# A change to a kernel

A Trainium2 kernel in raw Bass. Each change is traced through the code before it is run; then its result is given, and at the end why.

## The inputs

From the reference program:

~~~python
D_MODEL = 1024
BATCH = 1
SEQ = 256
DEPTH = 2
CTX_LEN = 256
GRID_W = 64
HEAD_DIM = 64
D_CONV = 256
CONV_W = 3
H_NA = 6
WIN_R_MAX = 8
WIN_C = 16
H_Q = 6
H_KV = 2
WINDOW = 128
BLK_Q = 128
ROPE_BASE = 10000.0
D_NA = H_NA * HEAD_DIM
D_SW = H_Q * HEAD_DIM
D_KV = H_KV * HEAD_DIM
D_MIX = D_CONV + D_NA + D_SW
N_BRANCH = 3
IN_COLS = 3 * D_CONV + 3 * D_NA + D_SW + 2 * D_KV + N_BRANCH * D_MODEL
N_GROUPS = 4
EXP_PER_GROUP = 8
N_EXPERTS = N_GROUPS * EXP_PER_GROUP
TOP_K = 2
D_EXPERT = 256
MOE_BLK = 256
EPS = 1e-6
NEG_INF = -1e30
kernel_name = "hybrid_conv_natten_swa_hmoe_dit"
_drawn_inputs = setup_inputs
def setup_inputs(seed: int = 0) -> dict:
    key = jax.random.key(seed)
    ks = jax.random.split(key, 26)
    f32 = jnp.float32
    def nrm(k, shape, scale):
        return jax.random.normal(k, shape, f32) * scale
    w_branch = jnp.concatenate([
        nrm(ks[12], (DEPTH, D_CONV, D_MODEL), D_CONV ** -0.5),
        nrm(ks[13], (DEPTH, D_NA, D_MODEL), D_NA ** -0.5),
        nrm(ks[14], (DEPTH, D_SW, D_MODEL), D_SW ** -0.5)], axis=1)
    return {
        "x": nrm(ks[0], (BATCH, SEQ, D_MODEL), 1.0),
        "c": nrm(ks[1], (BATCH, D_MODEL), 1.0),
        "ctx": nrm(ks[2], (BATCH, CTX_LEN, D_MODEL), 1.0),
        "c_ctx": nrm(ks[3], (D_MODEL,), 1.0),
        "w_mod": nrm(ks[4], (DEPTH, D_MODEL, 6 * D_MODEL), 0.5 * D_MODEL ** -0.5),
        "b_mod": nrm(ks[5], (DEPTH, 6 * D_MODEL), 0.02),
        "g_attn": 1.0 + nrm(ks[6], (DEPTH, D_MODEL), 0.05),
        "g_ffn": 1.0 + nrm(ks[7], (DEPTH, D_MODEL), 0.05),
        "w_in": nrm(ks[8], (DEPTH, D_MODEL, IN_COLS), D_MODEL ** -0.5),
        "conv_w": nrm(ks[9], (DEPTH, CONV_W, D_CONV), CONV_W ** -0.5),
        "rpb": nrm(ks[10], (DEPTH, H_NA, 2 * WIN_R_MAX - 1, 2 * WIN_C - 1), 0.1),
        "sinks": nrm(ks[11], (DEPTH, H_Q), 0.5),
        "w_branch": w_branch,
        "w_o": nrm(ks[15], (DEPTH, D_MODEL, D_MODEL), D_MODEL ** -0.5),
        "w_rg": nrm(ks[16], (DEPTH, D_MODEL, N_GROUPS), D_MODEL ** -0.5),
        "b_rg": nrm(ks[17], (DEPTH, N_GROUPS), 0.01),
        "w_re": nrm(ks[18], (DEPTH, D_MODEL, N_EXPERTS), D_MODEL ** -0.5),
        "b_re": nrm(ks[19], (DEPTH, N_EXPERTS), 0.01),
        "w_e_gate": nrm(ks[20], (DEPTH, N_EXPERTS, D_MODEL, D_EXPERT), D_MODEL ** -0.5),
        "w_e_up": nrm(ks[21], (DEPTH, N_EXPERTS, D_MODEL, D_EXPERT), D_MODEL ** -0.5),
        "w_e_down": nrm(ks[22], (DEPTH, N_EXPERTS, D_EXPERT, D_MODEL), D_EXPERT ** -0.5),
        "g_final": 1.0 + nrm(ks[23], (D_MODEL,), 0.05),
    }
def setup_inputs(seed=0):
    import zlib
    import numpy as np
    out = dict(_drawn_inputs(seed))
    spreads = {}
    factors = {'rpb': 23.741, 'sinks': 40.637, 'b_rg': 28.707, 'b_re': 7.946}
    for name, (base, spread) in spreads.items():
        noise = np.random.default_rng([zlib.crc32(name.encode()), seed]).standard_normal(out[name].shape)
        drawn = base * np.exp(spread * noise) if base else spread * noise
        out[name] = __import__('jax').numpy.asarray(drawn.astype(out[name].dtype))
    for name, factor in factors.items():
        out[name] = (out[name] * factor).astype(out[name].dtype)
    return out
~~~

## The kernel

This version passes the check below. Parts that the changes do not touch are left out, as marked.

~~~python
from contextlib import ExitStack
import numpy as np
import concourse.bass as bass
from concourse import mybir
P = 128
D = 1024
KD = D // P
SEQ, CTX, DEPTH = 256, 256, 2
NTOK = SEQ + CTX
GRID_W, HD, D_CONV, CONV_W = 64, 64, 256, 3
H_NA, WIN_R_MAX, WIN_C = 6, 8, 16
H_Q, H_KV, WINDOW = 6, 2, 128
# ... lines 13 to 28 left out
SCALE = HD ** -0.5
CW = 256
SLOTS = 6
NPAIR = NE // 2
PPI = 4
# ... lines 34 to 40 left out
CAP = 64
# ... lines 42 to 52 left out
AX = mybir.AxisListType
# ... lines 54 to 56 left out
def constants():
# ... lines 58 to 84 left out
    c["iota_q"] = np.tile(np.arange(SEQ), (P, 1))
    c["slot0"] = np.tile(np.arange(NE) * CAP, (P, 1))
    c["thr"] = np.tile(np.arange(1, NBK) * CAP, (P, 1))
# ... lines 88 to 96 stand in the diff
SPARE = [[17, 23, 19], [15, 19, 23, 17, 27, 21, 25, 29]]
SPARE_UP = [[25], [25]]
def weight_stream():
    out = []
    for l in range(DEPTH):
        if l == 0:
            out += [("mod", 0, 4 * sec + j) for _, sec in MODS[:2] for j in range(4)]
        out += [("in", l, c) for c in IN_ORDER]
        out += [("mod", k, 4 * sec + j) for k, sec in MOD_IN[l] for j in range(4)]
# ... lines 106 to 112 stand in the diff
            if p == CHECKED:
                out += down
            if p + 1 < NPAIR:
# ... lines 116 to 125 left out
STREAM = weight_stream()
# ... lines 127 to 180 left out
STEPS = [steps(l) for l in range(DEPTH)]
STEP0 = [0, len(STEPS[0])]
QT = [4, 2]
QN = [q * P for q in QT]
QT0 = [0, 4]
# ... lines 186 to 191 left out
def lin(i, first, per):
    return first if i is None else i * per + first
def program(nc, t, out):
    ctx = ExitStack()
    with ctx:
# ... lines 197 to 202 left out
        def sem(name):
            return ctx.enter_context(nc.semaphore(name))
# ... lines 205 to 207 left out
        at, C = 0, {}
# ... lines 209 to 211 left out
        ident = C["ident"]
        ring = sb("ring", [P, SLOTS, KD * CW])
        X = sb("X", [P, 4, D])
# ... lines 215 to 220 left out
        modr = sb("modr", [P, DEPTH, 6, CW])
# ... lines 222 to 226 left out
        cond32 = sb("cond32", [P, KD, 32])
        w_router = sb("w_router", [P, KD, NR])
        g_rows = sb("g_rows", [P, DEPTH, CW])
        f_mul = sb("f_mul", [P, KD, 2])
        f_add = sb("f_add", [P, KD, 2])
# ... lines 232 to 239 left out
        top_g = sb("top_g", [P, 4, 8])
        idx_g = sb("idx_g", [P, 4, 8], U32)
        top_e = sb("top_e", [P, 4, 8])
        idx_e = sb("idx_e", [P, 4, 8], U32)
        rt = sb("rt", [P, 64])
        slots_f = sb("slots_f", [P, 2, 4])
# ... lines 246 to 254 left out
        htok = arena[:, 12:20, :].rearrange("p (t a) b -> p t (a b)", a=2)
# ... lines 256 to 264 left out
        xeT = [tile(4 * b, 4).rearrange("p (k s) -> p k s", k=KD) for b in range(2)]
        th_hi, th_lo = (h[:, :, :].rearrange("p k n -> p (k n)").rearrange("p (t d) -> p t d", t=4) for h in (h_hi, h_lo))
        sel = [att_r[:, 1320 + 1024 * b:2344 + 1024 * b].rearrange("p (t s) -> p t s", t=4) for b in range(2)]
        sel_one = att[:, 3368:4392].rearrange("p (t s) -> p t s", t=4)
        sel_spill = arena_r[:, 8, 0:4 * CAP].rearrange("p (t s) -> p t s", t=4)
        sel_spill_one = arena[:, 9, 0:4 * CAP].rearrange("p (t s) -> p t s", t=4)
        sel_slot = sb("sel_slot", [P, 2, 4])
# ... lines 272 to 285 left out
        S = [att[:, 1032 * b:1032 * b + 1032].rearrange("p (t c) -> p t c", t=2) for b in range(3)]
# ... lines 287 to 295 left out
        prod = att[:, 256:512].rearrange("p (c t e) -> p c t e", c=2, t=4)
        both = att[:, 512:640].rearrange("p (t e) -> p t e", t=4)
# ... lines 298 to 301 left out
        g8 = att[:, 1280:1312].rearrange("p (t e) -> p t e", t=4)
# ... lines 303 to 305 left out
        banks = ctx.enter_context(nc.psum_tensor("banks", [P, 8, 512], F32))
# ... lines 307 to 315 left out
        f_cols_done = sem("f_cols_done")
        f_col_ready = sem("f_col_ready")
# ... lines 318 to 323 left out
        h_rows = sem("h_rows")
# ... lines 325 to 332 left out
        mod_done = sem("mod_done")
        mod_out = sem("mod_out")
# ... lines 335 to 379 left out
        upd_ready = sem("upd_ready")
# ... lines 381 to 388 left out
        router_exp_in = sem("router_exp_in")
        router_exp = sem("router_exp")
# ... lines 391 to 396 left out
        th_hi_ready = sem("th_hi_ready")
        th_lo_ready = sem("th_lo_ready")
# ... lines 399 to 404 stand in the diff
        e_up_done = sem("e_up_done")
        silu_ready = sem("silu_ready")
# ... lines 407 to 413 left out
        spill_dma = [sem(f"spill_dma{l}") for l in range(DEPTH)]
        spill_out = [sem(f"spill_out{l}") for l in range(DEPTH)]
        spill_step = [sem(f"spill_step{l}") for l in range(DEPTH)]
# ... lines 417 to 436 left out
        def landed(eng, key, i=None):
            j = AT[key]
            eng.wait_ge(loaded[j % SLOTS], lin(i, LOADED[j], 16 * 3 * UNROLL // SLOTS))
# ... lines 440 to 442 left out
        HT_OF = [[(True, True)] * KD, [(k // 2 % 2 == 0, k // 2 % 2 == 1) for k in range(KD)]]
        def hT_count(l, k):
# ... lines 445 to 457 stand in the diff
        def unit_read(u):
            kind, l, c = SPLIT[u // UNITS]
# ... lines 460 to 478 left out
        SUM_BANKS = [slice(0, 3, 2), slice(4, 7, 2), slice(1, 4, 2), slice(5, 8, 2)]
# ... lines 480 to 494 left out
        def load_rev(eng, l, heads=range(H_NA)):
            for r in range(2):
                for h in heads:
                    off = ((l * H_NA + h) * RPB_R + 5 - r) * RPB_C - 48
                    src = bass.AP(t["rpb"].tensor, off, [[1, GRID_W], [RPB_C, 6], [1, GRID_W]])
                    dst = rev[r * GRID_W:(r + 1) * GRID_W, h * 384:(h + 1) * 384]
# ... lines 501 to 506 left out
        def _(sp):
# ... lines 508 to 515 left out
            def load(j, i=None, e=None):
                kind, l, c = STREAM[j]
                dst = chunk(STREAM[j])
# ... lines 519 to 521 left out
                if kind == "mod":
                    sec, j2 = divmod(c, 4)
# ... lines 524 to 553 left out
                elif kind == "wo":
                    src = t["w_o"][l].rearrange("(k p) n -> p k n", p=P)[:, :, c * CW:(c + 1) * CW]
                    sp.dma_start(dst, src).then_inc(done, 16)
                else:
                    name = {"eg": "w_e_gate", "eu": "w_e_up", "ed": "w_e_down"}[kind]
                    w = t[name][l, c] if e is None else t[name][l][bass.ds(e, 1)].rearrange("a r n -> (a r) n")
                    sp.dma_start(ring[:, j % SLOTS, :], w.rearrange("(p k) n -> p (k n)", p=P)).then_inc(done, 16)
            def load_spare(l, b):
                if b == 0:
                    sp.wait_ge(branch_done, 24 * (l + 1))
                elif b == 2 and l:
                    sp.wait_ge(xn_dve, 8)
                    sp.wait_ge(xn_act, 8)
                elif b == 2:
                    sp.wait_ge(upd_ready, 4 * QT[0])
                elif b == 5:
                    sp.wait_ge(col_ready, 4)
                elif b == 6:
                    sp.wait_ge(y_gated, QT0[1])
                    sp.wait_ge(th_lo_ready, QT0[1] + QT[1])
# ... lines 574 to 580 stand in the diff
                    src = t["w_e_down"][l, SPARE[l][b]].rearrange("(p k) n -> p k n", k=2)[:, k, :]
                    sp.dma_start(spares[l][b][k], src).then_inc(landing, 16)
            def load_spare_up(l):
                src = t["w_e_up"][l, SPARE_UP[l][0]].rearrange("(p k) n -> p (k n)", p=P)
                sp.dma_start(spare_up, src).then_inc(spare_up_in, 16)
            def spill(l):
                sp.wait_ge(meta_ready, l + 1)
                n_spill = sp.value_load(meta[0:1, 0:1], min_val=0, max_val=SPILL[l])
                with sp.If(n_spill > 0):
                    with sp.Fori(0, SPILL[l]) as b:
                        with sp.If(b < n_spill):
                            e = sp.value_load(meta[0:1, bass.ds(b + 1, 1)], min_val=0, max_val=NE - 1)
                            sp.wait_ge(spill_step[l], b * 12 + 1)
                            for dst, name in ((spill_gu[0], "w_e_gate"), (spill_gu[1], "w_e_up"),
                                              (spill_d, "w_e_down")):
                                w = t[name][l][bass.ds(e, 1)].rearrange("a r n -> (a r) n")
                                sp.dma_start(dst, w.rearrange("(p k) n -> p (k n)", p=P)).then_inc(spill_dma[l], 16)
# ... lines 598 to 643 left out
        def _(pool):
            seq = [0]
            def link(ins):
                seq[0] += 1
                ins.then_inc(pool_seq, 1)
                pool.wait_ge(pool_seq, seq[0])
# ... lines 650 to 742 left out
            for l in range(DEPTH):
                conv(l)
                rows_out(l, 2)
                if l:
                    pool.wait_ge(y_gated, QT0[1])
# ... lines 748 to 761 left out
        def _(pe):
            mm, turn = nc.tensor.matmul, nc.tensor.transpose
            def mod(l, sec, j2):
# ... lines 765 to 777 stand in the diff
                pe.wait_ge(f_col_ready, 2 * (l + 1))
                for tt in range(QT[l]):
                    pe.wait_ge(f_x_dve, QT0[l] + tt + 1)
                    pe.wait_ge(f_x_act, QT0[l] + tt + 1)
                    s, b = divmod(tt, 2)
                    for k in range(KD):
                        at = (k % 2) * SEQ + b * P
                        rows = htok[:, tt, k * P:(k + 1) * P] if l else htok[:, tt, k::KD]
                        ins = turn(banks[:, k // 2 * 2 + s, at:at + P], rows, ident)
# ... lines 787 to 799 stand in the diff
                for k in range(KD):
                    for j in range(4):
                        ins = mm(banks[32 * j:32 * j + 32, bank, at + 2 * k:at + 2 * k + 2], modr[:, l, sec, k::KD],
                                 ident[:, 32 * j:32 * j + 2], start=True, stop=True)
                ins.then_inc(cols_done, 1)
            def turn_xn(l, tt, ks):
# ... lines 806 to 810 left out
                for k in ks:
                    at = (k % 2) * SEQ + b * P
# ... lines 813 to 839 left out
            def project(l):
                def bank(o):
# ... lines 842 to 922 left out
            def attention(l):
                n = len(STEPS[l])
                for s in range(-1, n + 2):
# ... lines 926 to 934 left out
                    if s % 2 and s + 2 < n:
                        scores(l, s + 1, 1)
# ... lines 937 to 942 stand in the diff
                n = QN[l]
                pe.wait_ge(o_ready, (STEP0[l] + len(STEPS[l])) // 2)
                pe.wait_ge(y_a_ready, 2 * (l + 1))
                def bank(pair, r):
# ... lines 947 to 984 left out
            def route(l):
# ... lines 986 to 995 left out
                for tt in range(QT[l]):
                    for half in range(2):
                        ins = mm(banks[:, 2, tt * NR:(tt + 1) * NR], lgT[half][:, tt * P:(tt + 1) * P], ident[0:NR, 0:NR],
                                 start=half == 0, stop=half == 1)
# ... lines 1000 to 1007 stand in the diff
            def ranks(l):
                pe.wait_ge(pick_ready, l + 1)
                nt = QT[l]
# ... lines 1011 to 1054 left out
                        landed(pe, (kind, l, e), i)
                        ws.append(slot_of((kind, l, e)))
                return ws
# ... lines 1058 to 1064 stand in the diff
                    ins = pick_x(l, sel[n % 2], 2 * q + kk, banks[:, X_BANK + q % 2, kk * SEQ:(kk + 1) * SEQ])
                ins.then_inc(xe_turned, 1)
# ... lines 1067 to 1083 stand in the diff
                    for k in range(KD):
                        ins = mm(banks[:, k, 0:SEQ], th_lo[:, tt, k * P:(k + 1) * P], picked[:, tt, :], start=False, stop=tt == nt - 1)
                        if tt == nt - 1 and k % 2:
                            ins.then_inc(xe_turned, 1)
            def step_gu(l, p, i=None):
                n = E0[l] + p
                ws = pair("eg", l, p, i)
                if n:
# ... lines 1092 to 1097 stand in the diff
                if n:
                    pe.wait_ge(hid_ready, lin(i, n, PPI))
                widen(x, U_BANK, ws).then_inc(e_up_done, 1)
            def step_h(l, p, i=None):
                n = E0[l] + p
                if n:
                    pe.wait_ge(hidT_ready, lin(i, n, PPI))
                pe.wait_ge(hid_ready, lin(i, n + 1, PPI))
# ... lines 1106 to 1131 left out
            def own_sums(l):
                n = E0[l] + NPAIR - 1
                pe.wait_ge(own_t_ready, l + 1)
                for tt in range(QT[l]):
                    at = SUM_BANKS[tt]
# ... lines 1137 to 1188 left out
            def spill(l):
                pe.wait_ge(meta_ready, l + 1)
                n_spill = pe.value_load(meta[0:1, 0:1], min_val=0, max_val=SPILL[l])
                with pe.If(n_spill > 0):
                    pe.wait_ge(y_out, E0[l] + CHECKED)
                    pe.wait_ge(hid_ready, E0[l] + CHECKED + 1)
                    with pe.Fori(0, SPILL[l]) as b:
                        with pe.If(b < n_spill):
                            step = spill_step[l]
                            pe.wait_ge(step, b * 12 + 3)
                            for k in range(KD):
                                at = k % 4 * P
# ... lines 1201 to 1213 left out
            for l in range(DEPTH):
# ... lines 1215 to 1231 left out
                    for tt in range(4):
                        turn_xn(1, tt, range(KD))
                project(l)
# ... lines 1235 to 1259 stand in the diff
            seq = [0]
            fn = nc.scalar.activation
# ... lines 1262 to 1268 left out
            fn(cond_s[:, :, :], cond[:, :, :], ACT.Silu).then_inc(cond_act, 1)
            def root_table():
                fn(stat[:, 16:17], ident[:, 0:1], ACT.Sqrt)
            def ffn_squares(l, c):
                for tt in range(QT[l]):
                    act.wait_ge(x_attn, 4 * QT0[l] + c * QT[l] + tt + 1)
                    at = slice(c * CW, (c + 1) * CW)
                    fn(htok[:, tt, at], X[:, tt, at], ACT.Square, accum_out=sq[:, 4 * tt + c:4 * tt + c + 1]).then_inc(f_sq_done, 1)
            def ffn_norm(l):
# ... lines 1278 to 1290 left out
                for k in range(KD):
                    if HT_OF[l][k][0]:
                        act.wait_ge(h_turned, 2 * N0[m] + k // 2 + 1)
                        fn(hT[k][:, 0:SEQ], banks[:, k // 2 * 2, k % 2 * SEQ:(k % 2 + 1) * SEQ], ACT.Identity,
                           bias=f_add[:, k, 0:1], scale=f_mul[:, k, 0:1]).then_inc(hT_act, 1)
# ... lines 1296 to 1307 left out
            def begin(l):
                key = ("in", l, 0)
                def full(k):
                    act.wait_ge(h_turned, 2 * N0[2 * l] + k // 2 + 1)
                    fn(h_full[k][:, 0:SEQ], banks[:, k // 2 * 2, k % 2 * SEQ:(k % 2 + 1) * SEQ], ACT.Identity, bias=col_add[:, k, 0:1],
                       scale=col_mul[:, k, 0:1]).then_inc(h_full_act, 1)
# ... lines 1314 to 1336 left out
            def project(l):
                begin(l)
                for ch in IN_ORDER:
                    if ch:
                        split_ahead(split_w, ("in", l, ch), ("in", l, IN_NEXT[ch]) if ch in IN_NEXT else None)
                    for o, (what, c, arg) in enumerate(OUTS[l]):
                        if by_act(o) and c == ch:
                            act.wait_ge(proj_done, l * N_OUT + o + 1)
                            dst, n = out_place(l, what, c, arg)
                            fn(dst, banks[:, o % 8, 0:n], ACT.Copy).then_inc(out_act, 1)
            def attention(l):
# ... lines 1348 to 1350 left out
                for s in range(n + 3):
# ... lines 1352 to 1369 left out
                    if s < n:
# ... lines 1371 to 1375 left out
                        fn(S[s % 3][:, :, k0:k0 + CTX], banks[:, 2 * (s % 2) + 1, :].rearrange("p (b k) -> p b k", b=2), ACT.Copy,
                           scale=SCALE).then_inc(s_act, 1)
# ... lines 1378 to 1415 left out
            def route(l):
                nt = QT[l]
                if l:
                    act.wait_ge(wo_done, 4 * (QT0[l] + nt))
                    for tt in range(nt):
                        act.wait_ge(f_x_act, QT0[l] + tt + 1)
                        act.wait_ge(f_x_dve, QT0[l] + tt + 1)
# ... lines 1423 to 1441 stand in the diff
                    act.wait_ge(hid_ready, lin(i, n - 1, PPI))
                act.wait_ge(e_gate_done, lin(i, n + 1, PPI))
                fn(act_g[n % 2], banks[:, G_BANK, 0:DE], ACT.Silu).then_inc(silu_ready, 1)
            def take_y(l, p, i=None):
                n = E0[l] + p
                b = n % 2
                if n >= 2:
                    act.wait_ge(y_stored[b], lin(i, stores(n, b), 16 * PPI // 2))
                act.wait_ge(down_done, lin(i, n + 1, PPI))
                fn(y_sb[b], banks[:, Y_BANK:Y_BANK + 2, :].rearrange("p a b -> p (a b)"), ACT.Copy).then_inc(y_out, 1)
            def take_last(l):
# ... lines 1453 to 1456 left out
                fn(y_sb[b][:, 0:512], banks[:, Y_BANK, :], ACT.Copy).then_inc(y_half_out, 1)
                act.wait_ge(down_done, n + 1)
                fn(y_sb[b][:, 512:D], banks[:, Y_BANK + 1, :], ACT.Copy).then_inc(y_out, 1)
# ... lines 1460 to 1466 stand in the diff
                    if l == 0:
                        take_y(l, p)
# ... lines 1469 to 1547 left out
            for half in range(2):
                at = slice(512 * half, 512 * half + 512)
                act.wait_ge(fin_ready, 2 + half)
                act.dma_start(out[0, P:2 * P, at], htok[:, 1, at]).then_inc(stored, 16)
            act.wait_ge(stored, 48)
        @block.vector
        def _(dve):
            v = nc.vector
            seq = [0]
            def link(ins):
                seq[0] += 1
                ins.then_inc(dve_seq, 1)
                dve.wait_ge(dve_seq, seq[0])
            link(v.memset(cond32[:, :, :], 0.0))
            dve.wait_ge(cond_act, 1)
            for s in range(2):
                v.tensor_copy(cond32[:, :, s], cond_s[:, s, :]).then_inc(cond_ready, 1)
            def mod_add(l, sec):
                n = MOD_AT[(l, sec)]
                if n == 0:
# ... lines 1568 to 1574 stand in the diff
                    ins = v.scalar_tensor_tensor(dst, dst, 1.0, g_rows[:, l, :], ALU.add, ALU.mult)
                ins.then_inc(mod_out, 1)
# ... lines 1577 to 1580 left out
            def scale_x(l, tt):
# ... lines 1582 to 1585 left out
                v.tensor_scalar(xn[tt][:, 0:512], X[:, tt, 0:512], r, None, ALU.mult).then_inc(xn_dve, 1)
            def columns(l, sec):
                bank, at = COL_BANK[(l, sec)]
# ... lines 1589 to 1599 left out
            def begin(l):
                key = ("in", l, 0)
# ... lines 1602 to 1621 left out
            def ffn_norm(l):
                m, nt = 2 * l + 1, QT[l]
                dve.wait_ge(f_sq_done, 4 * (QT0[l] + nt))
                link(v.tensor_reduce(stat[:, 0:nt], sq[:, 0:4 * nt].rearrange("p (t c) -> p t c", c=4), AX.X, ALU.add))
# ... lines 1626 to 1639 stand in the diff
                                              X[:, tt, 0:512].rearrange("p (s k) -> p k s", k=KD), r, None, ALU.mult)
                    else:
                        ins = v.tensor_scalar(htok[:, tt, 0:512], X[:, tt, 0:512], r, None, ALU.mult)
                    ins.then_inc(f_x_dve, 1)
                dve.wait_ge(f_col_ready, 2 * (l + 1))
# ... lines 1645 to 1651 left out
            def rest_rows(l, tiles):
                for tt in tiles:
                    dve.wait_ge(th_hi_ready, QT0[l] + tt + 1)
                    v.tensor_tensor(th_lo[:, tt, :], htok[:, tt, :], th_hi[:, tt, :].bitcast(F32), ALU.subtract).then_inc(th_lo_ready, 1)
# ... lines 1656 to 1660 left out
            def project(l):
                begin(l)
                for ch in IN_ORDER:
                    if ch:
                        split_ahead(split_w, ("in", l, ch), ("in", l, IN_NEXT[ch]) if ch in IN_NEXT else None)
                    for o, (what, c, arg) in enumerate(OUTS[l]):
                        if what in ("chan", "val") and c == ch and not by_act(o):
                            dve.wait_ge(proj_done, l * N_OUT + o + 1)
                            dst, n = out_place(l, what, c, arg)
# ... lines 1670 to 1700 left out
            def attention(l):
# ... lines 1702 to 1704 left out
                for s in range(n + 2):
# ... lines 1706 to 1708 left out
                    if s < n:
# ... lines 1710 to 1724 left out
                        if family == "win":
                            link(v.tensor_copy(buf[:, :, w - 1:w],
                                               sinks_bc[:, h:h + 1].unsqueeze(1).to_broadcast([P, 2, 1])))
                    if s >= 2:
# ... lines 1729 to 1734 stand in the diff
                        if g - 2 >= 2:
                            dve.wait_ge(pv_done, (g - 2) // 2)
                        v.tensor_copy(PT[s % 2][:, 0:k, 0:P], banks[:, 4, 0:k * P].rearrange("p (k q) -> p k q", k=k))\
# ... lines 1738 to 1794 left out
            def residual(l):
                dve.wait_ge(gate_a_in[l], 16 * (2 - l))
                for c in range(4):
                    split_ahead(split_w, ("wo", l, c), ("wo", l, c + 1) if c < 3 else None)
                    for tt in range(QT[l]):
                        r = c * QT[l] + tt
                        dve.wait_ge(wo_done, 4 * QT0[l] + r + 1)
                        if r >= 4:
                            dve.wait_ge(x_attn, 4 * QT0[l] + r - 3)
                        v.tensor_tensor(upd[r % 4], banks[:, r % 8, 0:CW], gate_bc[tt // 2][:, c * CW:(c + 1) * CW],
                                        ALU.mult).then_inc(upd_ready, 1)
            def route(l):
# ... lines 1807 to 1811 left out
                link(v.tensor_tensor(lg[:, 0:nt, :], banks[:, 2, 0:nt * NR].rearrange("p (t n) -> p t n", t=nt),
                                     b_router[:, :].unsqueeze(1).to_broadcast([P, nt, NR]), ALU.add))
                link(v.tensor_copy(g8[:, 0:nt, 0:NG], lg[:, 0:nt, 0:NG]))
                for tt in range(nt):
# ... lines 1816 to 1825 stand in the diff
                link(v.tensor_tensor(oh, C["iota"][:, 0:NG].unsqueeze(1).to_broadcast([P, nt, NG]),
                                     rt[:, 0:nt].unsqueeze(2).to_broadcast([P, nt, NG]), ALU.is_equal))
# ... lines 1828 to 1846 left out
                v.tensor_tensor(rt[:, 12:12 + nt], top_e[:, 0:nt, 1], top_e[:, 0:nt, 0], ALU.subtract)\
                    .then_inc(router_exp_in, 1)
# ... lines 1849 to 1854 stand in the diff
                link(v.tensor_tensor(wts[:, 1, 0:nt], wts[:, 0, 0:nt], rt[:, 16:16 + nt], ALU.mult))
                here = rt[:, 32:32 + 2 * nt].rearrange("p (c t) -> p c t", c=2)
                cut = rt[:, 40:40 + 2 * nt].rearrange("p (c t) -> p c t", c=2)
# ... lines 1858 to 1865 left out
                        ins = v.tensor_scalar(own[c][:, tt, :], C["iota_q"][:, 0:P], last_slot[:, c, tt:tt + 1],
                                              wts[:, c, tt:tt + 1], ALU.is_equal, ALU.mult)
# ... lines 1868 to 1871 left out
                    ins = v.tensor_scalar(one[:, tt, :], C["iota_q"][:, 0:n], sel_slot[:, 1, tt:tt + 1], None, ALU.is_equal)
                return ins
            def either(l, dst, one, n):
                for tt in range(QT[l]):
                    ins = v.scalar_tensor_tensor(dst[:, tt, :], C["iota_q"][:, 0:n], sel_slot[:, 0, tt:tt + 1], one[:, tt, :],
                                                 ALU.is_equal, ALU.add)
                return ins
            def select(l, d, i=None):
# ... lines 1880 to 1886 stand in the diff
                dve.wait_ge(sel_slot_ready, lin(i, n + 1, PPI // 2))
# ... lines 1888 to 1894 stand in the diff
                ge = rt[:, 56:56 + 2 * nt].rearrange("p (c t) -> p c t", c=2)
                def picked(dst, table):
                    link(v.tensor_tensor(prod[:, 0, 0:nt, :], pick[:, 0, 0:nt, :], table, ALU.mult))
                    link(v.tensor_tensor(prod[:, 1, 0:nt, :], pick[:, 1, 0:nt, :], table, ALU.mult))
                    link(v.tensor_reduce(dst, prod[:, :, 0:nt, :], AX.X, ALU.add))
                def small(n):
# ... lines 1901 to 1908 stand in the diff
                    picked(rr, rank[:, 0:nt, :])
                    dve.wait_ge(rank_done, 2 * l + 2)
# ... lines 1911 to 1928 left out
                slots = slots_f[:, :, 0:nt]
# ... lines 1930 to 1936 left out
            def row_list(l):
                for half in range(2):
                    at = slice(half * CAP, half * CAP + CAP)
# ... lines 1940 to 1958 left out
            def take_xT(l, d, q, i=None):
                n = Q0[l] + d
                if q == 0 and n >= 2:
                    dve.wait_ge(e_up_done, lin(i, 2 * n - 2, PPI))
                dve.wait_ge(xe_turned, lin(i, 4 * n + q + 1, 2 * PPI))
                if d == 0:
                    at = [banks[:, 2 * q + kk, 0:SEQ] for kk in range(2)]
# ... lines 1966 to 1977 stand in the diff
                ins.then_inc(xeT_ready, 1)
            def take_hid(l, p, i=None):
                n = E0[l] + p
                if n >= 2:
                    dve.wait_ge(hid_turned, lin(i, n - 1, PPI))
                dve.wait_ge(silu_ready, lin(i, n + 1, PPI))
                dve.wait_ge(e_up_done, lin(i, n + 1, PPI))
                v.tensor_tensor(hid[n % 2], act_g[n % 2], banks[:, U_BANK, 0:DE], ALU.mult).then_inc(hid_ready, 1)
            def take_hidT(l, p, i=None):
                n = E0[l] + p
                if n >= 2:
                    dve.wait_ge(down_done, lin(i, n - 1, PPI))
                dve.wait_ge(hid_turned, lin(i, n + 1, PPI))
# ... lines 1991 to 2051 left out
            def spill(l):
                n_spill = dve.value_load(meta[0:1, 0:1], min_val=0, max_val=SPILL[l])
                step = spill_step[l]
                slots = sel_slot[:, :, 0:QT[l]]
                link(v.tensor_scalar(slots, slots_f[:, :, 0:QT[l]], -float(MAIN), None, ALU.add))
                with dve.If(n_spill > 0):
                    with dve.Fori(0, SPILL[l]) as b:
                        with dve.If(b < n_spill):
# ... lines 2060 to 2068 left out
                            else:
                                for k in range(KD):
                                    at = k % 4 * P
# ... lines 2072 to 2131 left out
            for l in range(DEPTH):
# ... lines 2133 to 2144 left out
                residual(l)
                ffn_norm(l)
# ... lines 2147 to 2159 stand in the diff
                combine()
                for q in range(AHEAD):
                    split_w(("in", 1, 0), q)
# ... lines 2163 to 2192 left out
~~~

## The check

Each version is built for the chip and then run in the instruction-level simulator with its race detector on. The run must end, and the outputs must be finite and agree with the reference within bounds. A version can fail by a data race, a semaphore race, a deadlock, NaN or inf, wrong values, a read of memory that it has not written, or a refusal by the build. The simulator fills memory that was never written with NaN and refuses most reads of bytes that still belong to an earlier tile.

## Change 1, to the kernel above

~~~diff
--- before.py
+++ after.py
@@ -88,9 +88,8 @@
     c["in_half"] = (p % CAP)[:, None]
     c["row_out"] = p[:, None] + P * np.arange(NPAIR)[None] + NO_ROW
     return np.concatenate([c[n].astype(np.float32) for n in CONST_COLS], axis=1)
-MOD_IN = [[(0, 2), (0, 4), (0, 3)], [(1, 2), (1, 4), (1, 3)]]
-MOD_ROUTE = [[(0, 5), (1, 1), (1, 0)], [(1, 5)]]
-MODS = [(0, 1), (0, 0)] + MOD_IN[0] + MOD_ROUTE[0] + MOD_IN[1] + MOD_ROUTE[1]
+MOD_IN = [[(0, 4), (0, 3), (0, 2), (0, 5), (1, 1), (1, 0)], [(1, 4), (1, 3), (1, 2), (1, 5)]]
+MODS = [(0, 1), (0, 0)] + MOD_IN[0] + MOD_IN[1]
 MOD_AT = {key: n for n, key in enumerate(MODS)}
 IN_ORDER = [0, 1, 2, 3, 4, 5, 8, 9, 6, 7]
 IN_NEXT = dict(zip(IN_ORDER, IN_ORDER[1:]))
@@ -106,7 +105,6 @@
         for n in range(4):
             out += [("gate", l, 3 * n + b) for b in range(3)] + [("branch", l, n)]
         out += [("wo", l, c) for c in range(4)]
-        out += [("mod", k, 4 * sec + j) for k, sec in MOD_ROUTE[l] for j in range(4)]
         out += [(kind, l, e) for kind in ("eg", "eu") for e in (0, 1)]
         for p in range(NPAIR):
             down = [("ed", l, e) for e in (2 * p, 2 * p + 1) if e not in SPARE[l]]
@@ -399,6 +397,8 @@
         sel_slot_ready = sem("sel_slot_ready")
         sel_one_ready = sem("sel_one_ready")
         sel_ready = sem("sel_ready")
+        sel_first = sem("sel_first")
+        xeT_act = sem("xeT_act")
         xe_turned = sem("xe_turned")
         xeT_ready = sem("xeT_ready")
         e_gate_done = sem("e_gate_done")
@@ -445,13 +445,12 @@
             return tuple(sum(x[e] for x in HT_OF[l][:k + 1]) + (KD if l else 0) for e in range(2))
         COL_BANK = {(0, 1): (7, 0), (0, 0): (7, 0), (1, 1): (6, 0), (1, 0): (6, 2 * KD)}
         MOD_BANK, O_BANK = 7, 6
-        ROW_BANKS = [(3, 0), (4, 5), (3, 0), (4, 5)]
-        ROUTE_BANK = {(0, 5): 0, (1, 1): 7, (1, 0): 6, (1, 5): 0}
-        def mod_bank(l, sec):
-            return ROUTE_BANK.get((l, sec), MOD_BANK)
+        ROW_BANKS = [(3, 0), (4, 5), (6, 7), (3, 0)]
+        F_COL = {4: 256, 3: 256 + 2 * KD}
+        F_COL_STEP = [8, 5]
+        MOD_STEP = [[0, 1, 2, 3, 4, 5, 6, 7] + [10 + 14 * q // 16 for q in range(16)], [5 * q // 8 for q in range(8)] + [6 + 6 * q // 8 for q in range(8)]]
         def mod_chunks(l, s):
-            n = 4 * len(MOD_IN[l])
-            return range(n * s // len(STEPS[l]), n * (s + 1) // len(STEPS[l]))
+            return [q for q, at in enumerate(MOD_STEP[l]) if at == s]
         E0 = [0, NPAIR]
         Q0 = [0, NQUAD]
         ZEROED = 16 * ROWS_D // P
@@ -574,7 +573,7 @@
                 else:
                     sp.wait_ge(wo_done, 4 * (QT0[l] + QT[l]))
                 if b == 7:
-                    sp.wait_ge(f_cols_done, 4)
+                    sp.wait_ge(f_cols_done, 2)
                     sp.wait_ge(row_out[(1, 5)], 16)
                 landing = spare_in[b] if b < 3 else spare_late_in
                 for k in range(2):
@@ -765,13 +764,16 @@
                 n = MOD_AT[(l, sec)]
                 if n == 0 and j2 == 0:
                     pe.wait_ge(cond_ready, 2)
-                if n and j2 == 0 and (l, sec) not in ROUTE_BANK:
+                if n and j2 == 0:
                     pe.wait_ge(mod_out, n)
+                for m in range(DEPTH):
+                    if j2 == 0 and (l, sec) == MOD_IN[m][2]:
+                        pe.wait_ge(f_col_ready, 2 * (m + 1))
                 landed(pe, ("mod", l, 4 * sec + j2))
                 w = mod_chunk(("mod", l, 4 * sec + j2))
                 for k in (0, 1):
                     for q in range(4):
-                        ins = mm(banks[32 * q:32 * q + 32, mod_bank(l, sec), 0:CW], cond32[:, 2 * j2 + k, :],
+                        ins = mm(banks[32 * q:32 * q + 32, MOD_BANK, 0:CW], cond32[:, 2 * j2 + k, :],
                                  w[:, k, q * CW:(q + 1) * CW], start=j2 == 0 and k == 0, stop=j2 == 3 and k == 1)
                 ins.then_inc(mod_done, 1)
             def turn_h(l):
@@ -787,13 +789,14 @@
                         if b and k % 2:
                             ins.then_inc(h_turned, 1)
             def ffn_columns(l):
-                for sec, bank in ((4, 6), (3, 7)):
-                    pe.wait_ge(mod_out, MOD_AT[(l, sec)] + 1)
+                for sec in (4, 3):
+                    pe.wait_ge(mod_out, MOD_AT[MOD_IN[l][1]] + 1)
                     for k in range(KD):
+                        at = F_COL[sec] + 2 * k
                         for j in range(4):
-                            ins = mm(banks[32 * j:32 * j + 32, bank, 2 * k:2 * k + 2], modr[:, l, sec, k::KD],
+                            ins = mm(banks[32 * j:32 * j + 32, MOD_BANK, at:at + 2], modr[:, l, sec, k::KD],
                                      ident[:, 32 * j:32 * j + 2], start=True, stop=True)
-                    ins.then_inc(f_cols_done, 1)
+                ins.then_inc(f_cols_done, 1)
             def columns(l, sec):
                 bank, at = COL_BANK[(l, sec)]
                 pe.wait_ge(mod_out, MOD_AT[(l, sec)] + 1)
@@ -937,6 +940,10 @@
                     if 0 <= s - 1 < n:
                         for i in mod_chunks(l, s - 1):
                             mod(*MOD_IN[l][i // 4], i % 4)
+                        if s - 1 == F_COL_STEP[l]:
+                            ffn_columns(l)
+                pe.wait_ge(f_col_ready, 2 * (l + 1))
+                pe.wait_ge(mod_out, 2 + len(MOD_IN[0]) + l * len(MOD_IN[1]))
                 pe.wait_ge(s_act, STEP0[l] + n)
                 pe.wait_ge(s_dve, lat_steps(l, n - 1))
             def merge(l):
@@ -1000,8 +1007,8 @@
                 ins.then_inc(lg_done, 1)
             def turn_rows(tiles):
                 for tt in tiles:
-                    if tt >= 2:
-                        pe.wait_ge(th_hi_ready, tt - 1)
+                    if tt == 3:
+                        pe.wait_ge(th_hi_ready, 1)
                     for k in range(KD):
                         ins = turn(banks[:, ROW_BANKS[tt][k // 4], k % 4 * P:(k % 4 + 1) * P], hT[k][:, tt * P:(tt + 1) * P], ident)
                     ins.then_inc(h_rows, 1)
@@ -1058,7 +1065,7 @@
             def step_x(l, d, q, i=None):
                 n = Q0[l] + d
                 if q == 0:
-                    pe.wait_ge(sel_ready, lin(i, n + 1, PPI // 2))
+                    pe.wait_ge(sel_ready, lin(i, n - l, PPI // 2))
                 if 4 * n + q >= 2:
                     pe.wait_ge(xeT_ready, lin(i, 4 * n + q - 1, 2 * PPI))
                 for kk in range(2):
@@ -1067,17 +1074,13 @@
             def first_x(l):
                 n = Q0[l]
                 nt = QT[l]
-                pe.wait_ge(sel_ready, n + 1)
                 if l == 0:
-                    pe.wait_ge(th_hi_ready, 3)
+                    pe.wait_ge(th_hi_ready, 4)
                 picked = sel[n % 2]
-                for k in range(KD):
-                    for key in MOD_ROUTE[l][1:]:
-                        if k == ROUTE_BANK[key]:
-                            pe.wait_ge(mod_out, MOD_AT[key] + 1)
-                    for tt in range(nt):
-                        if k == 0:
-                            pe.wait_ge(th_hi_ready, QT0[l] + tt + 1)
+                for tt in range(nt):
+                    pe.wait_ge(th_hi_ready, QT0[l] + tt + 1)
+                    pe.wait_ge(sel_first, QT0[l] + tt + 1)
+                    for k in range(KD):
                         mm(banks[:, k, 0:SEQ], th_hi[:, tt, k * P:(k + 1) * P], picked[:, tt, :], start=tt == 0, stop=False)
                 for tt in range(nt):
                     pe.wait_ge(th_lo_ready, QT0[l] + tt + 1)
@@ -1092,6 +1095,8 @@
                     pe.wait_ge(silu_ready, lin(i, n, PPI))
                 if p % 2 == 0:
                     pe.wait_ge(xeT_ready, lin(i, 4 * (n // 2 + 1), 2 * PPI))
+                    if p == 0:
+                        pe.wait_ge(xeT_act, l + 1)
                 x = xeT[n // 2 % 2][:, :, p % 2 * P:(p % 2 + 1) * P]
                 widen(x, G_BANK, ws).then_inc(e_gate_done, 1)
                 ws = pair("eu", l, p, i)
@@ -1235,25 +1240,14 @@
                 attention(l)
                 merge(l)
                 out_proj(l)
-                pe.wait_ge(upd_ready, 4 * QT0[l] + 3 * QT[l])
-                for j2 in range(4):
-                    mod(*MOD_ROUTE[l][0], j2)
                 pe.wait_ge(upd_ready, 4 * (QT0[l] + QT[l]))
-                ffn_columns(l)
-                pe.wait_ge(mod_out, MOD_AT[MOD_ROUTE[l][0]] + 1)
                 turn_h(l)
                 route(l)
                 if l == 0:
-                    turn_rows((0, 1))
-                for k, sec in MOD_ROUTE[l][1:2]:
-                    for j2 in range(4):
-                        mod(k, sec, j2)
+                    turn_rows((0, 1, 2))
                 ranks(l)
                 if l == 0:
-                    turn_rows((2, 3))
-                for k, sec in MOD_ROUTE[l][2:]:
-                    for j2 in range(4):
-                        mod(k, sec, j2)
+                    turn_rows((3,))
                 experts(l)
         @block.scalar
         def _(act):
@@ -1423,19 +1417,19 @@
                         fn(th_hi[:, tt, :], htok[:, tt, :], ACT.Copy).then_inc(th_hi_ready, 1)
                 act.wait_ge(lgT_done, l + 1)
                 fn(lgT[0][:, 0:QN[l]], banks[0:NR, 0, 0:QN[l]], ACT.Copy).then_inc(lgT_out, 1)
+                if l == 0:
+                    for tt in range(4):
+                        act.wait_ge(h_rows, tt + 1)
+                        for dst in (htok[:, tt, :], th_hi[:, tt, :]):
+                            for half, b in enumerate(ROW_BANKS[tt]):
+                                ins = fn(dst[:, half * 512:half * 512 + 512], banks[:, b, :], ACT.Copy)
+                        ins.then_inc(th_hi_ready, 1)
                 for r, (dst, src) in enumerate((
-                    (prod[:, 0, 0:nt, 0:8], prod[:, 0, 0:nt, 0:8]),
+                    (g8[:, 0:nt, :], g8[:, 0:nt, :]),
                     (rt[:, 16:16 + nt], rt[:, 12:12 + nt]),
                 )):
                     act.wait_ge(router_exp_in, 2 * l + r + 1)
                     fn(dst, src, ACT.Exp).then_inc(router_exp, 1)
-                    if l == 0:
-                        for tt in (2 * r, 2 * r + 1):
-                            act.wait_ge(h_rows, tt + 1)
-                            for dst in (htok[:, tt, :], th_hi[:, tt, :]):
-                                for half, b in enumerate(ROW_BANKS[tt]):
-                                    ins = fn(dst[:, half * 512:half * 512 + 512], banks[:, b, :], ACT.Copy)
-                            ins.then_inc(th_hi_ready, 1)
             def silu(l, p, i=None):
                 n = E0[l] + p
                 if n >= 2:
@@ -1460,7 +1454,18 @@
             def take_own(l):
                 act.wait_ge(own_turned, l + 1)
                 fn(own_t[:, 0:QN[l]], banks[:, X_BANK, 0:QN[l]], ACT.Copy).then_inc(own_t_ready, 1)
+            def take_first(l):
+                n = Q0[l]
+                for q in range(4):
+                    k = 2 * q + 1
+                    act.wait_ge(xe_turned, 4 * n + q + 1)
+                    if l:
+                        ins = fn(xeT[n % 2][:, k, :], banks[:, k, 0:SEQ], ACT.Identity, bias=f_add[:, k, 0:1], scale=f_mul[:, k, 0:1])
+                    else:
+                        ins = fn(xeT[n % 2][:, k, :], banks[:, k, 0:SEQ], ACT.Copy)
+                ins.then_inc(xeT_act, 1)
             def experts(l):
+                take_first(l)
                 silu(l, 0)
                 for p in range(2):
                     silu(l, p + 1)
@@ -1568,7 +1573,7 @@
                     dve.wait_ge(bias_in, 16 * 2 * DEPTH)
                 dve.wait_ge(mod_done, 4 * n + 4)
                 dst = modr[:, l, sec, :]
-                ins = v.tensor_tensor(dst, banks[:, mod_bank(l, sec), 0:CW], dst, ALU.add)
+                ins = v.tensor_tensor(dst, banks[:, MOD_BANK, 0:CW], dst, ALU.add)
                 if sec == 4:
                     link(ins)
                     dve.wait_ge(g_rows_in, 16 * 2 * DEPTH)
@@ -1626,14 +1631,8 @@
                 v.tensor_scalar(stat[:, 4:8], stat[:, 0:4], 1.0 / D, EPS, ALU.mult, ALU.add).then_inc(ms_ready, 1)
                 dve.wait_ge(std_ready, MS0[m] + 1)
                 v.reciprocal(stat[:, 12:16], stat[:, 8:12]).then_inc(f_rstd_ready, 1)
-                mod_add(*MOD_ROUTE[l][0])
                 dve.wait_ge(f_rstd_ready, l + 1)
                 for tt in range(nt):
-                    if tt == nt // 2:
-                        for n, (dst, bank) in enumerate(((f_mul, 6), (f_add, 7))):
-                            dve.wait_ge(f_cols_done, 2 * l + n + 1)
-                            v.tensor_copy(dst[:, :, :], banks[:, bank, 0:2 * KD].rearrange("p (k s) -> p k s", s=2))\
-                                .then_inc(f_col_ready, 1)
                     r = stat[:, 12 + tt:13 + tt]
                     if l:
                         ins = v.tensor_scalar(htok[:, tt, :].rearrange("p (k s) -> p k s", k=KD)[:, :, 0:64],
@@ -1729,6 +1728,12 @@
                         for i in mod_chunks(l, s - 2):
                             if i % 4 == 3:
                                 mod_add(*MOD_IN[l][i // 4])
+                        if s - 2 == F_COL_STEP[l]:
+                            dve.wait_ge(f_cols_done, l + 1)
+                            for sec, dst in ((4, f_mul), (3, f_add)):
+                                at = F_COL[sec]
+                                v.tensor_copy(dst[:, :, :], banks[:, MOD_BANK, at:at + 2 * KD].rearrange("p (k s) -> p k s", s=2))\
+                                    .then_inc(f_col_ready, 1)
                     if 0 <= s - 2 < n:
                         k = 2 if STEPS[l][s - 2][2] else 4
                         dve.wait_ge(p_turned, g - 1)
@@ -1816,10 +1821,10 @@
                     ins = v.max(top_g[:, tt, :], g8[:, tt, :])
                 link(ins)
                 for tt in range(nt):
-                    v.max_index(idx_g[:, tt, :], top_g[:, tt, :], g8[:, tt, :])
-                v.tensor_tensor(prod[:, 0, 0:nt, 0:8], g8[:, 0:nt, :], top_g[:, 0:nt, 0:1].to_broadcast([P, nt, 8]),
+                    ins = v.max_index(idx_g[:, tt, :], top_g[:, tt, :], g8[:, tt, :])
+                link(ins)
+                v.tensor_tensor(g8[:, 0:nt, :], g8[:, 0:nt, :], top_g[:, 0:nt, 0:1].to_broadcast([P, nt, 8]),
                                 ALU.subtract).then_inc(router_exp_in, 1)
-                dve.wait_ge(router_exp_in, 2 * l + 1)
                 link(v.tensor_copy(rt[:, 0:nt], idx_g[:, 0:nt, 0]))
                 oh = cnt[:, 0:4 * nt].rearrange("p (t g) -> p t g", g=NG)
                 pen = cnt[:, 16:16 + 4 * nt].rearrange("p (t g) -> p t g", g=NG)
@@ -1849,6 +1854,7 @@
             def weights(l):
                 nt = QT[l]
                 dve.wait_ge(router_exp, 2 * l + 2)
+                link(v.tensor_reduce(rt[:, 4:4 + nt], g8[:, 0:nt, :], AX.X, ALU.add))
                 link(v.tensor_scalar(rt[:, 20:20 + nt], rt[:, 16:16 + nt], 1.0, None, ALU.add))
                 link(v.tensor_tensor(rt[:, 24:24 + nt], rt[:, 20:20 + nt], rt[:, 4:4 + nt], ALU.mult))
                 link(v.reciprocal(wts[:, 0, 0:nt], rt[:, 24:24 + nt]))
@@ -1880,7 +1886,13 @@
                 n = Q0[l] + d
                 slots = sel_slot[:, :, 0:QT[l]]
                 if d == 0:
-                    ins = v.tensor_copy(slots, slots_f[:, :, 0:QT[l]])
+                    v.tensor_copy(slots, slots_f[:, :, 0:QT[l]]).then_inc(sel_slot_ready, 1)
+                    dve.wait_ge(sel_slot_ready, n + 1)
+                    for tt in range(QT[l]):
+                        link(v.tensor_scalar(sel_one[:, tt, :], C["iota_q"][:, 0:SEQ], sel_slot[:, 1, tt:tt + 1], None, ALU.is_equal))
+                        v.scalar_tensor_tensor(sel[n % 2][:, tt, :], C["iota_q"][:, 0:SEQ], sel_slot[:, 0, tt:tt + 1],
+                                               sel_one[:, tt, :], ALU.is_equal, ALU.add).then_inc(sel_first, 1)
+                    return
                 else:
                     ins = v.tensor_scalar(slots, slots, -float(SEQ), None, ALU.add)
                 ins.then_inc(sel_slot_ready, 1)
@@ -1888,7 +1900,7 @@
                 equal(l, sel_one, SEQ).then_inc(sel_one_ready, 1)
                 if n >= 2:
                     dve.wait_ge(xe_turned, lin(i, 4 * (n - 1), 2 * PPI))
-                dve.wait_ge(sel_one_ready, lin(i, n + 1, PPI // 2))
+                dve.wait_ge(sel_one_ready, lin(i, n - l, PPI // 2))
                 either(l, sel[n % 2], sel_one, SEQ).then_inc(sel_ready, 1)
             def place(l, later):
                 nt = QT[l]
@@ -1901,8 +1913,6 @@
                     return rt[:, n:n + 2 * nt].rearrange("p (c t) -> p c t", c=2)
                 rr, s0, s1 = small(32), small(40), small(48)
                 if not later:
-                    dve.wait_ge(router_exp, 2 * l + 1)
-                    link(v.tensor_reduce(rt[:, 4:4 + nt], prod[:, 0, 0:nt, 0:8], AX.X, ALU.add))
                     picked(s0, C["slot0"].unsqueeze(1).to_broadcast([P, nt, NE]))
                     dve.wait_ge(rank_done, 2 * l + 1)
                     link(v.tensor_copy(rank[:, 0:nt, :], banks[:, 1, 0:nt * NE].rearrange("p (t e) -> p t e", t=nt)))
@@ -1966,12 +1976,12 @@
                 else:
                     at = [banks[:, X_BANK + q % 2, kk * SEQ:(kk + 1) * SEQ] for kk in range(2)]
                 if l == 0 and d == 0:
-                    ins = v.tensor_copy(xeT[n % 2][:, 2 * q:2 * q + 2, :], banks[:, 2 * q:2 * q + 2, 0:SEQ])
+                    ins = v.tensor_copy(xeT[n % 2][:, 2 * q, :], at[0])
                 elif l == 0:
                     ins = v.tensor_copy(xeT[n % 2][:, 2 * q:2 * q + 2, :],
                                         banks[:, X_BANK + q % 2, :].rearrange("p (k s) -> p k s", k=2))
                 else:
-                    for kk in range(2):
+                    for kk in range(1 if d == 0 else 2):
                         k = 2 * q + kk
                         ins = v.tensor_scalar(xeT[n % 2][:, k, :], at[kk],
                                               f_mul[:, k, 0:1], f_add[:, k, 0:1], ALU.mult, ALU.add)
@@ -2147,13 +2157,9 @@
                 if l:
                     rest_rows(1, range(2))
                 route(l)
-                if l == 0:
-                    mod_add(*MOD_ROUTE[0][1])
                 place(l, False)
                 if l == 0:
-                    rest_rows(0, range(2))
-                    mod_add(*MOD_ROUTE[0][2])
-                    rest_rows(0, range(2, 4))
+                    rest_rows(0, range(4))
                 experts(l)
                 if l:
                     continue
~~~

### Trace

1. Hunks in order.
- `MOD_IN`, `MODS`: `MOD_ROUTE` sections join the attention lists; order now (0,4),(0,3),(0,2),(0,5),(1,1),(1,0).
- `weight_stream`: 12 and 4 late mod chunks move before the gates.
- New semaphores `sel_first`, `xeT_act`.
- `ROW_BANKS`, `F_COL`, `F_COL_STEP`, `MOD_STEP`, `mod_chunks`.
- `load_spare`: `f_cols_done` 4 becomes 2.
- PE `mod`: always bank 7, new `f_col_ready` wait.
- `ffn_columns`: bank 7 columns 256 to 287, one increment.
- PE `attention`: calls `ffn_columns`, two closing waits.
- `turn_rows`, `step_x`, `first_x`, `step_gu`, PE main sequence.
- ACT: row copies before the exps, exp in `g8`, new `take_first`.
- DVE: `mod_add`, `ffn_norm`, `attention`, `route`, `weights`, `select`, `place`, `take_xT`, main sequence.

2. Mod schedule. Layer 0: q 0..7 at steps 0..7; `10 + 14 * q // 16` gives 10,10,11,12,13,14,15,16,17,17,18,19,20,21,22,23. All 24 chunks fit 24 steps. Layer 1: 0,0,1,1,2,3,3,4, then 6,6,7,8,9,9,10,11. The generator of `STEPS` is left out, but QT 4 against 2 and these lists are consistent with 24 and 12. `MOD_AT` gives (0,4)=2, (0,3)=3, (0,2)=4, (1,0)=7, (1,4)=8, (1,5)=11. Every chunk is consumed in stream order, and the totals per layer are unchanged, so later ring positions keep their slots.

3. Can PE and DVE wait on each other in attention? PE runs step s-1's chunks at loop s; DVE runs `mod_add` for step s-2 at its loop s. A section's last chunk is never in the same step as the next section's first: 3/4, 7/10, 12/13, 16/17, 19/20 in layer 0; 1/2, 4/6 and 8/9 in layer 1. At step 13 PE is in loop 14 and waits for `mod_out`, which DVE issues in loop 14 after scores that PE issued in loop 13. Progress holds. The last layer-0 `mod_add` is at DVE s=25, inside `range(n + 2)`.

4. `ffn_columns` at step 8 of layer 0, step 5 of layer 1. It waits `mod_out` for `MOD_IN[l][1]`: 4, then 10. DVE delivers those in loops 9 and 6, the same PE loops. DVE then waits `f_cols_done, l + 1`; the single increment per layer matches. The next mod section, `MOD_IN[m][2]`, waits `f_col_ready` 2 or 4, and DVE reaches that in loop 10 or 7, before PE needs it in loop 11 or 7. No cycle.

5. Does `start=True` in bank 7 destroy an open sum? The Trainium skill's PSUM page says a first matmul clears the written bits of the whole bank on its quadrants. The columns come after chunk 7 is summed and read, and before chunk 8 starts, so no group is open. Clearing bits during the columns leaves the earlier column data intact. Bank sharing with DVE reads is ordered by `mod_out` and `f_col_ready`. The closing waits, `f_col_ready` and `mod_out` 8 then 12, keep merge off bank 7.

6. Are `f_mul` and `f_add` overwritten too early in layer 1? Their layer-0 users fill `hT`, which the layer-0 router consumes on PE long before layer 1's `ffn_columns`. Layer 0's expert path does not use them. For `load_spare` b=7, the maximum of `f_cols_done` is now 2; 4 would hang. Its `row_out[(1, 5)]` wait covers the last section. Where `spares` lies is left out.

7. Row turns. tt 0,1,2 use banks (3,0),(4,5),(6,7), all distinct and clear of logits bank 2 and rank bank 1. Tile 3 reuses (3,0) after `th_hi_ready, 1`, which ACT posts after all four copies of tile 0. Banks 6 and 7 held `turn_h` output; the old code also wrote them with `mod` at this point. The intervening `hT` waits in PE `route` are left out.

8. Does moving the row copies before the exps close a cycle? ACT now waits `h_rows` 4, and tile 3 is turned after `ranks(0)`. `ranks` needs `pick_ready` and feeds `place`. DVE formerly waited `router_exp` in `place`; that wait and the reduction moved to `weights`. Thus `place` no longer needs an exp on the printed lines. `weights` reuses rt[32:] and rt[40:], `place`'s scratch, which suggests that it follows `place`; its call is left out.

9. `g8` in place. `max_index` is followed by `link`, so idle reads are done before the subtract overwrites `g8`. ACT waits `router_exp_in`, and `weights` waits `router_exp, 2 * l + 2` before reducing. The padding becomes exp of a very low value, as it did in `prod` if the pad is low; its fill is left out. `g8` is att 1280:1312; `sel` starts at 1320 and `sel_one` at 3368, and `prod` and `both` end at 640. No printed write touches it while it now lives longer.

10. `select` d=0: the slot copy increments `sel_slot_ready`, then is waited for at n+1. Each tile's `sel_one` is linked and each `sel_first` posts once: 1..4, then 5..6, matching `QT0[l] + tt + 1`. Since `sel_ready` and `sel_one_ready` lose one count per layer, `n - l` is right: layer 0 d=1 needs 1; layer 1 d=1 needs NQUAD-1+1 = n-1. The dropped `xe_turned` wait at layer 1 is covered, because DVE already waited for layer 1's ranks, behind all layer-0 selections on PE.

11. `first_x`: tile-outer order opens eight groups in eight separate banks, so `start=tt == 0` clears only its own. Before writing, `th_hi_ready, 4` covers the row banks and `sel_first` covers DVE's reads of banks 1 and 2.

12. `take_first`: ACT reads banks 1,3,5,7 after `xe_turned` 4n+q+1, posted at k=2q+1. DVE reads banks 0,2,4,6 and still posts four `xeT_ready`. All eight slices of `xeT` are written. For layer 1 the Identity with scale and bias equals DVE's multiply and add. The layer-1 overwrite follows the old gate and up matmuls through PE's order and `xe_turned`.

13. Could `step_x(d=1)` overwrite an odd bank that ACT still reads? Its wait at n=1, q=0 is `xeT_ready, 3`, which says nothing about ACT. `step_gu(l, 0)` waits `xeT_act, l + 1`, so the hazard closes if PE issues it first. The expert order is left out; the printed lines do not put `step_x` ahead.

14. Forecast: no certain fault is found. The riskiest new access is ACT's read of the odd banks, closed by `pe.wait_ge(xeT_act, l + 1)` before expert matmuls. The residual risk is a data race in step 13's unseen order, or an unseen overlap with `g8`. A pass is the likelier result.

Verdict before the run: it passes the check (chance of passing: 75 in 100).

### Result

The version passed the check. It also gave the right result on a Trainium2 chip.

## Why change 1 passed

A near version failed with a data race:

~~~text
PsumBankConflict: PSUM bank conflict (core 0): DVE READ(banks) and the earlier PE WRITE(banks) both use PSUM bank 7, partitions 0-31, and nothing orders them: the earlier instruction is PE instruction #959 and engine DVE is only synchronized with PE instructions through #938.
Prior Instruction I-2423 :  PE Matmult out=[dt.float32@banks_set+3850:[[4096, 32], [1, 2]]] in=[dt.float32@consts_set:[[2072, 128], [1, 2]], dt.float32@modr_set+1029:[[3072, 128], [8, 32]]] start_tensor_calc=True stop_tensor_calc=True tile_size=(128, 32) tile_position=(0, 0) 
[cut]
~~~

From that version to this one (the hunks that bear on the fault; 3 others are left out):

~~~diff
--- before.py
+++ after.py
@@ -448,8 +448,8 @@
         ROW_BANKS = [(3, 0), (4, 5), (6, 7), (3, 0)]
         F_COL = {4: 256, 3: 256 + 2 * KD}
-        F_COL_STEP = [{4: 7, 3: 11}, {4: 5, 3: 8}]
+        F_COL_STEP = [8, 5]
+        MOD_STEP = [[0, 1, 2, 3, 4, 5, 6, 7] + [10 + 14 * q // 16 for q in range(16)], [5 * q // 8 for q in range(8)] + [6 + 6 * q // 8 for q in range(8)]]
         def mod_chunks(l, s):
-            n = 4 * len(MOD_IN[l])
-            return range(n * s // len(STEPS[l]), n * (s + 1) // len(STEPS[l]))
+            return [q for q, at in enumerate(MOD_STEP[l]) if at == s]
         E0 = [0, NPAIR]
         Q0 = [0, NQUAD]
@@ -786,11 +789,12 @@
                         if b and k % 2:
                             ins.then_inc(h_turned, 1)
-            def ffn_columns(l, sec):
-                pe.wait_ge(mod_out, MOD_AT[(l, sec)] + 1)
-                for k in range(KD):
-                    at = F_COL[sec] + 2 * k
-                    for j in range(4):
-                        ins = mm(banks[32 * j:32 * j + 32, MOD_BANK, at:at + 2], modr[:, l, sec, k::KD],
-                                 ident[:, 32 * j:32 * j + 2], start=True, stop=True)
+            def ffn_columns(l):
+                for sec in (4, 3):
+                    pe.wait_ge(mod_out, MOD_AT[MOD_IN[l][1]] + 1)
+                    for k in range(KD):
+                        at = F_COL[sec] + 2 * k
+                        for j in range(4):
+                            ins = mm(banks[32 * j:32 * j + 32, MOD_BANK, at:at + 2], modr[:, l, sec, k::KD],
+                                     ident[:, 32 * j:32 * j + 2], start=True, stop=True)
                 ins.then_inc(f_cols_done, 1)
             def columns(l, sec):
@@ -1726,8 +1729,8 @@
                             if i % 4 == 3:
                                 mod_add(*MOD_IN[l][i // 4])
-                        for r, (sec, dst) in enumerate(((4, f_mul), (3, f_add))):
-                            if s - 2 == F_COL_STEP[l][sec]:
+                        if s - 2 == F_COL_STEP[l]:
+                            dve.wait_ge(f_cols_done, l + 1)
+                            for sec, dst in ((4, f_mul), (3, f_add)):
                                 at = F_COL[sec]
-                                dve.wait_ge(f_cols_done, 2 * l + r + 1)
                                 v.tensor_copy(dst[:, :, :], banks[:, MOD_BANK, at:at + 2 * KD].rearrange("p (k s) -> p k s", s=2))\
                                     .then_inc(f_col_ready, 1)
@@ -1819,5 +1822,6 @@
                 link(ins)
                 for tt in range(nt):
-                    v.max_index(idx_g[:, tt, :], top_g[:, tt, :], g8[:, tt, :])
+                    ins = v.max_index(idx_g[:, tt, :], top_g[:, tt, :], g8[:, tt, :])
+                link(ins)
                 v.tensor_tensor(g8[:, 0:nt, :], g8[:, 0:nt, :], top_g[:, 0:nt, 0:1].to_broadcast([P, nt, 8]),
                                 ALU.subtract).then_inc(router_exp_in, 1)
~~~

The easiest place to break was PSUM bank 7 during attention. `mod` now sums every section there, DVE's `mod_add` reads it there, and `ffn_columns` writes columns 256 to 287 of the same bank.

One line that keeps it right is `pe.wait_ge(mod_out, MOD_AT[MOD_IN[l][1]] + 1)`. It asks for 4 in layer 0, so the read of section (0,3) is over before any column matmul starts. In layer 0 the near version ran `ffn_columns(l, 4)` at step 7, right after chunk 7, behind `MOD_AT[(l, sec)] + 1`, which is only 3.

Its message fits. Offset 3850 is bank 7, column 266, and `modr_set+1029` is layer 0, section 4, `k` = 5. That is the 21st column matmul, and 959 minus 938 is 21, so #938 is likely the last matmul of chunk 7. The DVE reader, which the message does not name, is likely `mod_add(0, 3)`.

The opposite side is closed by `pe.wait_ge(f_col_ready, 2 * (m + 1))`, before section (0,2) overwrites a bank whose columns DVE is copying. No run shows that wait alone missing.

The rule is the PSUM page's: two engines must not use one bank and quadrant at once, even at other columns. The message applies it.

The trace in hindsight. The forecast was right. Steps 4 and 5 decided it: `mod_out` 4 and 10 before the columns, `f_col_ready` 2 and 4 after them.

Step 7 is false in "the old code also wrote them with `mod` at this point". Before `ranks(0)` the old code ran section (1,1), bank 7; section (1,0), bank 6, came after `ranks(0)`.

Step 8 is inexact in "that wait and the reduction moved to `weights`". Only the reduction moved; the wait in `place` was dropped, and the `router_exp, 2 * l + 2` wait that already stood in `weights` covers it.

Step 14 called ACT's odd-bank read in `take_first` riskiest, while the near version failed on a DVE read of bank 7 against the column matmuls.

Steps 2, 6, 7, 8, 9 and 13 rested in part on left-out lines. The pass settles, for the simulator, step 13's doubt about the odd banks and step 9's about `g8`; the stated chip run gave the right result.

To carry over. When work that shares a PSUM bank is moved next to a producer on the same engine, check that its wait covers the other engine's latest read of that bank, and that the next writer waits for the new reads as well.
